# A change to a kernel

A Trainium2 kernel in raw Bass. Each change is traced through the code before it is run; then its result is given, and at the end why.

## The inputs

From the reference program:

~~~python
D_MODEL = 1024
BATCH = 1
SEQ = 256
DEPTH = 2
HEAD_DIM = 64
N_HEADS_A = 4
N_HEADS_B = 4
N_HEADS_C = 4
N_HEADS_D = 4
N_KV_D = 2
DIFF_DIM = HEAD_DIM // 2
IDX_HEADS = 8
IDX_DIM = 64
TOPK_MAX = 256
WINDOW = 128
BLOCK = 128
D_FF = 4 * D_MODEL
D_PLE = 256
ROPE_THETA = 10000.0
EPS = 1e-6
NEG_INF = -1e30
MIX_WIDTH = (N_HEADS_A + N_HEADS_B + N_HEADS_C + N_HEADS_D) * HEAD_DIM
SPLIT_WIDTHS = (
    N_HEADS_A * HEAD_DIM, N_HEADS_A * HEAD_DIM, N_HEADS_A * HEAD_DIM,
    IDX_HEADS * IDX_DIM, IDX_DIM, IDX_HEADS,
    N_HEADS_B * HEAD_DIM, N_HEADS_B * HEAD_DIM, N_HEADS_B * HEAD_DIM,
    N_HEADS_B,
    N_HEADS_C * HEAD_DIM, N_HEADS_C * HEAD_DIM, N_HEADS_C * HEAD_DIM,
    N_HEADS_D * HEAD_DIM, N_KV_D * HEAD_DIM, N_KV_D * HEAD_DIM,
)
D_IN = sum(SPLIT_WIDTHS)
D_MIX = D_MODEL
A_DIM = D_MIX // 4
A_GROUPS = 4
A_CHUNK = 128
B_HEAD_DIM = 128
B_DIM = D_MIX // 2
B_HEADS = B_DIM // B_HEAD_DIM
B_CONV = 4
B_CHUNK = 64
C_HEAD_DIM = 64
C_QBLOCK = 128
def setup_inputs(seed=0):
    out = dict(first_inputs(seed))
    for name, value in second_inputs(seed + 1).items():
        if name != "x":
            out[name + "_2"] = value
    return out
def setup_inputs(seed=0):
    import zlib
    import numpy as np
    out = dict(_drawn_inputs(seed))
    spreads = {}
    factors = {'lambda_q2': 3.304,
     'a_ln_g_2': 25.028,
     'a_ln_b_2': 28.665,
     'a_bs_2': 7.547,
     'b_norm_g_2': 14.982}
    for name, (base, spread) in spreads.items():
        noise = np.random.default_rng([zlib.crc32(name.encode()), seed]).standard_normal(out[name].shape)
        drawn = base * np.exp(spread * noise) if base else spread * noise
        out[name] = __import__('jax').numpy.asarray(drawn.astype(out[name].dtype))
    for name, factor in factors.items():
        out[name] = (out[name] * factor).astype(out[name].dtype)
    return out
~~~

## The kernel

This version passes the check below. Parts that the changes do not touch are left out, as marked.

~~~python
import math
from contextlib import ExitStack
import numpy as np
import concourse.bass as bass
from concourse import mybir
F32 = mybir.dt.float32
F32R = mybir.dt.float32r
I32 = mybir.dt.int32
U32 = mybir.dt.uint32
ALU = mybir.AluOpType
ACT = mybir.ActivationFunctionType
AX_X = mybir.AxisListType.X
P = 128
D = 1024
S = 256
NTB = S // P
KT = D // P
DEPTH = 2
# ... lines 19 to 44 left out
LEAD = 4
SLOT = 2048
HALF = FF2 // 2
JT = HALF // P
# ... lines 49 to 74 left out
    for tb in range(NTB):
# ... lines 76 to 103 left out
        self.sem, self.made, self.seen = sem, 0, {}
# ... lines 105 to 107 left out
def build(nc, at, n_const, const_d, w, out_d):
    ctx = ExitStack()
    def sb(name, shape, dt=F32):
        return ctx.enter_context(nc.sbuf_tensor(name, shape, dt))
    def sig(name):
        return Signal(ctx.enter_context(nc.semaphore(name)))
    def parts_at(name, base, o, shape):
        return nc.alloc_sbuf_tensor_at(name, shape, F32R, offset=base + 4 * o)
    def padded_to(n):
        at_ = (nc.sbuf_base + 31) // 32 * 32
        if at_ % n:
            sb(f"gap_at_{at_}", [P, -at_ % n // 4])
        assert nc.sbuf_base % n == 0, nc.sbuf_base
        return nc.sbuf_base
    LINE = 1024
    ring_base = padded_to(LINE)
    ring = sb("ring", [P, R, SLOT])
    ring_lo = parts_at("ring_lo", ring_base, 0, [P, R, SLOT])
    ring_hi = sb("ring_hi", [P, H, SLOT], F32R)
    xTh_base = padded_to(LINE)
# ... lines 128 to 133 stand in the diff
    ARENA_N = 17472
    arena_base = padded_to(LINE)
    ARENA = sb("ARENA", [P, ARENA_N])
    AT_ = sb("AT_", [P, 8, P])
    RW = sb("RW", [P, KT, NE])
    RWS = sb("RWS", [P, KT, 2 * NE], F32R)
    RWh, RWl = RWS[:, :, 0:NE], RWS[:, :, NE:]
    C = sb("C", [P, n_const])
    COLS = sb("COLS", [P, N_TAPS + 8])
    SM = sb("SM", [P, 900])
    POS = sb("POS", [P, NTB], I32)
    IDX = sb("IDX", [P, NTB, 8], U32)
    FLAG = sb("FLAG", [P, 2], I32)
    TOKEN = sb("TOKEN", [P, NTB, 2], F32R)
    ROWS = sb("ROWS", [P, 1], U32)
    rows_d = nc.dram_tensor("rows_of_x", (S, D), F32, kind="Internal").ap()
    G = ctx.enter_context(nc.psum_tensor("G", [P, 6, 512], F32))
    T = [G[:, 4 + i, :] for i in range(2)]
    Sp = ctx.enter_context(nc.psum_tensor("Sp", [P, 2, 512], F32))
# ... lines 153 to 203 left out
    MKA = parts_at("MKA", arena_base, o, [P, NTB, S])
# ... lines 205 to 210 left out
    LF = sb("LF", [P, NTB, 4])
    GL = sb("GL", [P, NTB, 4])
    BETA = sb("BETA", [P, NTB, 4])
    ROT = sb("ROT", [P, 384])
# ... lines 215 to 217 left out
    RSIN32 = ROT[:, 320:384].rearrange("p (t n) -> p t n", t=2)
    ANG = ar(0, 96).rearrange("p (t n) -> p t n", t=2)
    KK_ = ar(96, 96).rearrange("p (t n) -> p t n", t=2)
    SN = ar(192, 96).rearrange("p (t n) -> p t n", t=2)
    SH = ar(288, 96).rearrange("p (t n) -> p t n", t=2)
# ... lines 223 to 228 stand in the diff
    P2 = ar(0, NTB * 1800).rearrange("p (t n) -> p t n", t=NTB)
    A2, Z2, BA2, C2 = 0, 512, 1024, 1032
    o2 = 3600
    PAD = ar(o2, 12 * (S + 3)).rearrange("p (b s) -> p b s", b=12)
    TTN = ar(o2, 1024).rearrange("p (t n) -> p t n", t=NTB)
# ... lines 234 to 236 left out
    o2 += 12 * (S + 3)
    CV = ar(o2, 12 * S).rearrange("p (b s) -> p b s", b=12)
    o2 += 12 * S
# ... lines 240 to 254 left out
    STATE = [a.rearrange("p (h e) -> p h e", h=4) for a in (ar(o2, 512), SQ[:, 1024:1536])]
# ... lines 256 to 305 left out
    w_used = sig("w_used")
# ... lines 307 to 310 left out
    g_dve, g_act = sig("g_taken_dve"), sig("g_taken_act")
# ... lines 312 to 329 left out
    p_full, p_taken = sig("probs_transposed"), sig("probs_taken")
    c_rotated = sig("differential_heads_rotated")
    d_rotated = sig("sliding_heads_rotated")
    in_half = sig("last_columns_first_block")
    mask_made = sig("selection_mask")
# ... lines 335 to 340 stand in the diff
    m_silu, m_hb = sig("e_silu"), sig("e_hidden")
    m_tf, m_th, m_tt = sig("e_t_full"), sig("e_t_high"), sig("e_t_taken")
    m_i, m_u, m_t, m_x = sig("e_token_of_slot"), sig("e_slots_known"), sig("e_token_of_slot_taken"), sig("e_token_rows")
    x_stored = sig("rows_of_x_stored")
    m_p, m_g, m_gd, m_ga = sig("e_slots"), sig("e_gathered"), sig("e_gather_taken_dve"), sig("e_gather_taken_act")
# ... lines 346 to 350 left out
    n_use = {"pe": 0, "dve": 0, "act": 0}
# ... lines 352 to 379 left out
    assert sorted(x for ch in IN_CHUNKS for x in ch) == [(0, 512), (512, 768), (768, 1280), (1280, 1792), (1792, 2304), (2304, 2816), (2816, 3328), (3328, D_IN)]
# ... lines 381 to 406 left out
    def slot_cols_of(buf, slot, width):
        return buf[:, slot, 0:4 * width].rearrange("p (k n) -> p k n", k=4)
# ... lines 409 to 411 left out
    def _(sp):
# ... lines 413 to 431 left out
        for tb in range(NTB):
            sp.dma_start(X[:, tb, :], w["x"][0, tb * P:(tb + 1) * P, :]).then_inc(x_loaded[tb].sem, 16)
        for n, use in enumerate(TILES):
# ... lines 435 to 437 left out
            if n >= R:
                sp.wait_ge(w_used.sem, n - R + 1)
# ... lines 440 to 446 left out
        def expert(i, e):
            ds = bass.ds(e, 1)
            for j in range(UNITS_E):
                u, c0 = j % KT, HALF * (j // (2 * KT) % 2)
                sp.wait_ge(w_used.sem, i * UNITS_E + (U0 + j - KT + 1))
# ... lines 452 to 457 left out
        sp.wait_ge(w_used.sem, U0)
# ... lines 459 to 465 left out
        for q, (tb, cs) in enumerate([(0, slice(0, D)), (1, slice(0, D // 2)), (1, slice(D // 2, D))]):
# ... lines 467 to 486 left out
    DOT_LAST = [XN[:, 0, 0:512], XN[:, 1, 512:1024]]
# ... lines 488 to 501 left out
    def prob_bank(u, kb):
        return G[:, 0, :] if kb == 1 and u >= NU - 2 else T[0]
    def half_bank(tb, half):
        return G[:, 1, :] if tb == 1 and half == 1 else T[0]
    HIGH_AT = (2, 3, 5, 6)
    LOW_AT = (2, 4)
    LOW_MID = (5,)
    LOW_HALVES = (6, 7)
    COLS_AT = (2, 3)
# ... lines 511 to 517 stand in the diff
    def _(pe):
        n_t, n_x, n_p = [0, 0], [0, 0], [0, 0]
        t_free = [None, None]
        made = {"dve": 0, "act": 0}
        need = [(0, 0)] * 4
        def weights():
            n = n_use["pe"]
            n_use["pe"] += 1
            pe.wait_ge(w_lo.sem, n + 1)
            return n % H, n % R
        def weights_high():
            n = n_use["pe"]
            n_use["pe"] += 1
            pe.wait_ge(w_hi.sem, n + 1)
            return n % H, n % R, n
        def weights_low(slots):
            pe.wait_ge(w_lo.sem, slots[2] + 1)
        def product_high(out, ah, al, bh, bl, start, stop, **kw):
            pe.matmul(out, ah, bh, start=start, stop=False, **kw)
            return pe.matmul(out, al, bh, start=False, stop=False, **kw)
        def product_low(out, ah, al, bh, bl, start, stop, **kw):
            return pe.matmul(out, ah, bl, start=False, stop=stop, **kw)
        def product(out, ah, al, bh, bl, start, stop, **kw):
            pe.matmul(out, ah, bh, start=start, stop=False, **kw)
            pe.matmul(out, ah, bl, start=False, stop=False, **kw)
            return pe.matmul(out, al, bh, start=False, stop=stop, **kw)
        def banks_free(banks):
            d, a = max(need[b][0] for b in banks), max(need[b][1] for b in banks)
            if d:
                pe.wait_ge(g_dve.sem, d)
            if a:
                pe.wait_ge(g_act.sem, a)
        def chunk_made(banks, by, times=1):
# ... lines 551 to 554 left out
        def bank_free_t(i):
            if t_free[i]:
                pe.wait_ge(t_free[i][0].sem, t_free[i][1])
# ... lines 558 to 570 left out
        def token_transposes(src, tb, ready):
            for i in range(2):
                ready(tb)
                transposes(i, [(T[i][:, k * P:(k + 1) * P], src[:, tb, (4 * i + k) * P:(4 * i + k + 1) * P]) for k in range(4)], parts=True)
        def cols_tile(slots, j, tb, width, bank, groups=range(4), product=product):
            bh, bl = slot_cols_of(ring_hi, slots[0], width), slot_cols_of(ring_lo, slots[1], width)
# ... lines 577 to 581 left out
        def rows_tile(slots, m, ah, al, k0, n, tb, out, groups=range(4), product=product):
            bh, bl = slot_rows_of(ring_hi, slots[0], m), slot_rows_of(ring_lo, slots[1], m)
# ... lines 584 to 592 left out
        def lead(src, ready, part, banks_of, slots_per_half, tail, after_first=None, ahead=1):
            slots = []
# ... lines 595 to 620 left out
            for j in range(LEAD):
                if j == 0:
                    bank_free_t(0)
                if j == slots_per_half:
                    bank_free_t(1)
                banks_free(banks_of(j, 1))
                if j == 2 and slots_per_half == 1:
                    low(3)
                if j == LEAD - 1 and tail:
                    part(slots[j], j, 1, range(1), product)
                    tail()
                    last = part(slots[j], j, 1, range(1, 4), product)
                else:
                    last = part(slots[j], j, 1, range(4), product)
                last.then_inc(w_used.sem, 1)
        def first_cols(src, ready, widths, by, times=1, by2=None, ahead=1):
            lead(src, ready, lambda slots, j, tb, groups, product: cols_tile(slots, j % 2, tb, widths[j // 2], 2 * (j // 2) + tb, groups, product),
                 lambda j, tb: [2 * (j // 2) + tb], 1, None, None, ahead)
            for q in range(2):
                chunk_made([2 * q, 2 * q + 1], by2 if q and by2 else by, times)
        def chunk_cols(width, banks, by):
            banks_free(banks)
            for j in range(2):
                slots = weights()
                for tb in range(NTB):
                    last = cols_tile(slots, j, tb, width, banks[tb])
                last.then_inc(w_used.sem, 1)
            chunk_made(banks, by)
# ... lines 649 to 657 stand in the diff
                last.then_inc(w_used.sem, 1)
                if t < len(behind):
                    behind[t]()
            all_evacuated()
            slots = []
            for tb in range(NTB):
# ... lines 664 to 669 stand in the diff
                        tail()
                    last = rows_tile(slots[j], 2, ah, al, k0, 2 * n_tiles, tb, g_of(tb), range(1 if tb and j == LEAD - 1 else 0, 4))
                    if tb:
                        last.then_inc(w_used.sem, 1)
                    elif j == LEAD - 1:
                        last.then_inc(g_half.sem, 1)
            tokens_made(by)
        def product_tokens(src, ready, by, tail, after_first=None):
            lead(src, ready, lambda slots, j, tb, groups, product: rows_tile(slots, 2, xTh, xTl, 2 * j, KT, tb, g_of(tb), groups, product),
                 lambda j, tb: [2 * tb, 2 * tb + 1], 2, tail, after_first)
            tokens_made(by)
        pe.wait_ge(c_loaded[0].sem, 16)
        for l in range(DEPTH):
            def xn_block(tb):
                pe.wait_ge(xn_ready.sem, xn_ready.next("pe"))
            def x_block(tb):
                pe.wait_ge(d2pe.sem, d2pe.next("pe"))
            if l == 0:
                token_transposes(XN, 0, xn_block)
            first_cols(XN, xn_block, [512, 512], ("act",), NTB, ahead=2)
# ... lines 690 to 710 left out
            for i in range(2, 5):
                b = 2 * (i % 2)
                banks_free([b, b + 1])
                for j in range(2):
                    slots = weights()
                    for tb in range(NTB):
                        last = cols_tile(slots, j, tb, 512, b + tb)
                    last.then_inc(w_used.sem, 1)
# ... lines 719 to 744 left out
            def last_columns(j, tb):
                bank = Sp[:, j // 2, :] if tb else G[:, 2 - 2 * (j // 2), :]
                width = widths[j // 2]
                bh, bl = slot_cols_of(ring_hi, last_cols[j][0], width), slot_cols_of(ring_lo, last_cols[j][1], width)
                toks = slice(tb * P, (tb + 1) * P)
                for k in range(4):
                    kk = 4 * (j % 2) + k
                    last = product(bank[:, 0:width], xTh[:, kk, toks], xTl[:, kk, toks], bh[:, k, :], bl[:, k, :], kk == 0, kk == KT - 1)
                if tb:
                    last.then_inc(w_used.sem, 1)
# ... lines 755 to 823 left out
            def out_rows(j, tb, groups=range(4)):
                if len(out_slots) == j:
                    out_slots.append(weights())
                bh, bl = slot_rows_of(ring_hi, out_slots[j][0], 2), slot_rows_of(ring_lo, out_slots[j][1], 2)
                toks = slice(tb * P, (tb + 1) * P)
                dst = G[:, 2:4, :] if tb else Sp
                for q in groups:
                    k, h = q // 2, q % 2
                    kk = (2 * j + k + 4) % KT
# ... lines 833 to 845 left out
            for u in range(NU):
# ... lines 847 to 867 left out
                if u == 2:
                    last_columns(2, 1)
                    rotated_transposes(QK_C, 1, c_rotated)
                    bank_free_t(0)
# ... lines 872 to 875 left out
                if u == 4:
                    pe.wait_ge(g_act.sem, G_ACT * l + 2 * IN_N)
                    bank_free_t(0)
                    out_rows(0, 0)
            made["act"] += NTB
            out_rows(0, 1, range(2, 4)).then_inc(w_used.sem, 1)
            output_transposes(1, 0)
            out_rows(1, 1).then_inc(w_used.sem, 1)
            bank_free_t(0)
            out_rows(2, 1).then_inc(w_used.sem, 1)
            out_rows(3, 1, range(1))
            token_transposes(XN, 0, xn_block)
            out_rows(3, 1, range(1, 4)).then_inc(w_used.sem, 1)
            chunk_made([0, 1], ("dve",))
            chunk_made([2, 3], ("dve",))
            def hidden(ch):
                pe.wait_ge(hb_ready.sem, hb_ready.next("pe"))
# ... lines 893 to 911 stand in the diff
                pe.wait_ge(a2pe.sem, a2pe.next("pe"))
                last = rows_tile(embed, 2, PLETh, PLETl, 0, 2, 1, Sp)
                last.then_inc(w_used.sem, 1)
            product_tokens(X, x_block, ("act",), lambda: token_transposes(XN, 0, xn_block) if l + 1 < DEPTH else token_transposes(X, 0, x_block), embed_second)
        def dilated_logits(u):
# ... lines 917 to 920 left out
            for m in ORDER:
                p0, qb, kb, kd = mp[m][:4]
                out = (T[m // 2] if u == 0 else G[:, m // 2, :])[:, (m % 2) * nk:(m % 2 + 1) * nk]
                last = pe.matmul(out, QKT2[p0:p0 + kd, qb, u * P:(u + 1) * P], QKT2[p0:p0 + kd, kb, 0:nk], start=True, stop=True)
            last.then_inc(scores.sem, 1)
            if u == 0:
                t_free[0] = t_free[1] = (taken, taken.seen.get("pe0", 0) + 1)
            taken.next("pe0")
        def dilated_transposes(u, kb):
            if kb == 0:
                pe.wait_ge(probs.sem, probs.next("pe"))
            transposes(1, [(T[1][:, m * P:(m + 1) * P], L2[:, u, m, kb * P:(kb + 1) * P]) for m in range(4)])
        def dilated_values(u):
            bank_free_t(1)
# ... lines 935 to 940 left out
        for l in range(DEPTH):
            def chunk_dots(bank, q0):
                for i in range(8):
                    tb, h = i // 4, i % 4
                    for rows in HALVES:
                        toks = slice(tb * P + rows.start, tb * P + rows.stop)
                        last = pe.matmul(bank[rows, i * CHUNK:(i + 1) * CHUNK], CV[:, 4 + h, toks], CV[:, q0 + h, toks], start=True, stop=True,
                                         skip_group_check=True)
# ... lines 949 to 951 left out
            for q, i in enumerate(SEQ2):
                n0, n1 = IN2_CHUNKS[i]
                b = 2 * (q % 2)
                if 1 <= i <= 3:
                    banks_free([b, b + 1])
                    out = G[:, b:b + 2, :].rearrange("p b (m s) -> p (b m) s", m=2)
                    for j in range(2):
                        sh, sl = weights()
                        wh, wl = slot_cols_of(ring_hi, sh, 512), slot_cols_of(ring_lo, sl, 512)
                        for m in range(4):
                            ms_ = slice(m * P, (m + 1) * P)
# ... lines 963 to 966 left out
                        last.then_inc(w_used.sem, 1)
# ... lines 968 to 970 left out
                if i == 5:
                    pe.wait_ge(misc_loaded.sem, 16 * (DEPTH + l + 1))
# ... lines 973 to 1010 left out
                if i == 6:
                    pe.wait_ge(d2pe.sem, d2pe.next("pe"))
                    bank_free_t(0)
                    chunk_dots(T[0], 4).then_inc(pe2d.sem, 1)
# ... lines 1015 to 1031 left out
            chunk_dots(T[1], 0).then_inc(pe2d.sem, 1)
# ... lines 1033 to 1081 left out
            for n in range(2 * NTB):
                tb, half = n // 2, n % 2
                rows = slice(half * CHUNK, (half + 1) * CHUNK)
                if n:
                    for h in range(H2):
                        last = pe.matmul(G[rows, 0, h * P:(h + 1) * P], WTs[:, half, tb * 4 + h, :], STATE[n % 2][:, h, :], start=True, stop=True,
                                         skip_group_check=True)
# ... lines 1089 to 1117 left out
            if l == 0:
                def hidden2(ch):
                    pe.wait_ge(hb_ready.sem, hb_ready.next("pe"))
# ... lines 1121 to 1131 left out
                pe.wait_ge(hb_ready.sem, hb_ready.seen["pe"] + 1)
# ... lines 1133 to 1162 left out
        pe.matmul(COUNTS[:, 8:16], ones, ANY[:, 0, :], start=False, stop=True, skip_group_check=True).then_inc(pe2d.sem, 1)
# ... lines 1164 to 1192 left out
        def expert_pe(i, first=False):
            def columns_e(j):
# ... lines 1195 to 1199 left out
                last.then_inc(w_used.sem, 1)
# ... lines 1201 to 1206 left out
            def down_e(hf, c0, c1):
                hi8, lo8 = (a[:, :, :].rearrange("p u n -> p (u n)") for a in (e_hi, e_lo))
                for c_ in range(c0, c1):
# ... lines 1210 to 1212 left out
                    kk = hf * JT + k
                    last = product(Sp[:, h, :], hEh[:, kk, :], hEl[:, kk, :], hi8[:, o_:o_ + 512], lo8[:, o_:o_ + 512],
                                   kk == 0, kk == FT2 - 1)
                    if (o_ + 512) // HALF > o_ // HALF:
                        last.then_inc(w_used.sem, 1)
# ... lines 1218 to 1271 left out
    def _(act):
# ... lines 1273 to 1275 left out
        def high_parts(upto):
            while n_hi[0] < min(upto, U0):
# ... lines 1278 to 1282 left out
                if n >= H:
                    act.wait_ge(w_used.sem, n - H + 1)
                nc.scalar.activation(ring_hi[:, n % H, 0:m], ring[:, n % R, 0:m], ACT.Copy).then_inc(w_hi.sem, 1)
        def met(n, ahead=H - 1):
            n_use["act"] += n
            high_parts(n_use["act"] + ahead)
        def full(n, ahead=H - 1):
            met(n, ahead)
            act.wait_ge(w_used.sem, n_use["act"])
# ... lines 1292 to 1294 left out
        def evac(dst):
            t1()
            n = dst.free_size()
            nc.scalar.activation(dst, T[1][:, 0:n].rearrange("p (k s) -> p k s", k=dst.shape[1]), ACT.Copy).then_inc(t_taken[1].sem, 1)
        def high_evac(i, dst, bank=None):
            n_x[i] += 1
            act.wait_ge(x_full[i].sem, n_x[i])
            nc.scalar.activation(dst, (T[i] if bank is None else bank)[:, :].rearrange("p (k s) -> p k s", k=dst.shape[1]), ACT.Copy).then_inc(x_hi[i].sem, 1)
# ... lines 1303 to 1310 left out
        def mean_square(src, tb):
            nc.scalar.activation(XN[:, tb, :], src, ACT.Square, scale=D ** -0.5, accum_out=ssq[:, tb:tb + 1]).then_inc(s_ssq.sem, 1)
        def block_sum(tb):
            if tb == 0:
                act.wait_ge(g_half.sem, g_half.next("act"))
            else:
                act.wait_ge(w_used.sem, n_use["act"])
        def mean_square_of_product(tb, src=G):
# ... lines 1319 to 1334 left out
        def heads_evac(dst, bank=T[0]):
            act.wait_ge(p_full.sem, p_full.next("act"))
            n = dst.free_size()
            nc.scalar.activation(dst, bank[:, 0:n].rearrange("p (k s) -> p k s", k=dst.shape[1]), ACT.Copy).then_inc(p_taken.sem, 1)
# ... lines 1339 to 1348 left out
        for l in range(DEPTH):
# ... lines 1350 to 1361 left out
            def columns_taken(i, tb, src):
# ... lines 1363 to 1366 left out
                last.then_inc(g_act.sem, 1)
# ... lines 1368 to 1420 left out
            act.wait_ge(w_used.sem, n_use["act"] + 2)
            columns_taken(5, 1, Sp[:, 0, :])
            n_used = n_use["act"]
            for u in range(NU):
                for kb in range(UNITS[u][2] + 1):
                    heads_evac(PT[:, kb, :, :], prob_bank(u, kb))
                if u in HIGH_AT:
                    met(1, LEAD)
                if u == 5:
                    high_evac_half(xTh[:, 0:4, 0:P])
                if u == 8:
                    high_evac(0, xTh[:, 4:8, P:2 * P], half_bank(1, 1))
                if u == 2:
                    heads_evac(QKT[:, QK_C:QK_C + 4, P:2 * P])
                if u == 3:
                    heads_evac(QKT[:, QK_D:QK_D + 4, P:2 * P])
                    high_evac_half(xTh[:, 4:8, 0:P])
                if u + 2 < NU:
                    exps(u + 2)
                if u == 3:
                    act.wait_ge(w_used.sem, n_used + 4)
                    columns_taken(6, 1, Sp[:, 1, :])
            def mixed(tb):
                mean_square_of_product(tb, G if tb else Sp)
                if tb == 0:
# ... lines 1446 to 1459 stand in the diff
            mean_square_of_product(0)
            met(0, 1)
            block_evac(0)
            met(0, 2)
            mean_square_of_product(1)
            act.wait_ge(pe2a.sem, pe2a.next("act"))
            nc.scalar.activation(PLR[:, 0, :], Sp[:, :, :].rearrange("p b n -> p (b n)"), ACT.Copy).then_inc(a2pe.sem, 1)
            met(1, 3)
            act.wait_ge(w_used.sem, n_use["act"])
            nc.scalar.activation(PLR[:, 1, :], Sp[:, :, :].rearrange("p b n -> p (b n)"), ACT.Copy).then_inc(a2d.sem, 1)
            met(0, 4)
            block_evac(1)
            def gate(tb):
                block_sum(tb)
                nc.scalar.activation(XN[:, tb, :], G[:, 2 * tb:2 * tb + 2, :].rearrange("p b n -> p (b n)"), ACT.Sigmoid).then_inc(g_act.sem, 1)
                if tb == 0 and l + 1 < DEPTH:
                    met(0, 1)
            if l + 1 < DEPTH:
# ... lines 1478 to 1485 left out
        for l in range(DEPTH):
# ... lines 1487 to 1514 left out
            for q, i in enumerate(SEQ2):
                n0, n1 = IN2_CHUNKS[i]
                b = 2 * (q % 2)
                if i == 4:
# ... lines 1519 to 1522 left out
                    act.wait_ge(w_used.sem, n_use["act"])
                else:
                    full(2)
                if i in (0, 4):
# ... lines 1527 to 1529 left out
                    last.then_inc(g_act.sem, 1)
                elif i <= 3:
                    nc.scalar.activation(PAD[:, 4 * (i - 1) + 2:4 * i, 3:], G[:, b + 1, :].rearrange("p (m s) -> p m s", m=2), ACT.Copy).then_inc(g_act.sem, 1)
                else:
                    o_ = BA2 + (n0 - 2560)
                    nc.scalar.activation(P2[:, 1, o_:o_ + n1 - n0], G[:, b + 1, 0:n1 - n0], ACT.Copy).then_inc(g_act.sem, 1)
# ... lines 1536 to 1557 left out
            for lv in range(1, LEVELS):
# ... lines 1559 to 1566 left out
                elif lv == NTB + 1:
# ... lines 1568 to 1570 left out
            nc.scalar.activation(WTs[:, :, :, :], Sp[:, :, :].rearrange("p c (i t) -> p c i t", i=8), ACT.Copy).then_inc(a2pe.sem, 1)
# ... lines 1572 to 1584 left out
            met(0, LEAD)
            block_evac(1)
            met(4, 1)
            block_evac(0)
            if l == 0:
                met(0, LEAD)
                block_evac(1)
                for ch in range(NCH2 + 1):
# ... lines 1593 to 1599 stand in the diff
                        high_evac((ch - 1) % 2, hT2h[:, 2 * ch - 2:2 * ch, :])
                met(FT2 // 2, 1)
                block_evac(0)
                met(0)
        block_evac(1)
        def first_tokens(half):
# ... lines 1606 to 1609 left out
            nc.scalar.activation(xgTh[:, 4 * half:4 * half + 4, :], G[:, 3 + half, :].rearrange("p (k j) -> p k j", k=4), ACT.Copy).then_inc(r_h.sem, 1)
        def gather_act(i):
            act.wait_ge(m_g.sem, i + 1)
            nc.scalar.activation(xgTh[:, :, :], G[:, 0:2, :].rearrange("p b (k j) -> p (b k) j", k=4), ACT.Copy).then_inc(m_ga.sem, 1)
        def result(n):
            act.wait_ge(w_used.sem, n * UNITS_E + U0)
            nc.scalar.activation(YBh[:, :], Sp[:, :, :].rearrange("p b n -> p (b n)"), ACT.Copy).then_inc(m_yh.sem, 1)
        def expert_act(i, first=False):
            def high_part(j):
                u = j % KT
                act.wait_ge(e_slot[u].sem, i * (16 * UNITS_E // KT) + 16 * (j // KT + 1))
                act.wait_ge(w_used.sem, i * UNITS_E + (U0 + j - KT + 1))
                nc.scalar.activation(e_hi[:, u, :], e_raw[:, u, :], ACT.Copy).then_inc(w_hi.sem, 1)
            def gates(hf):
                act.wait_ge(w_used.sem, i * UNITS_E + (U0 + (2 * hf + 1) * KT))
                nc.scalar.activation(HSe, G[:, 0:3, :].rearrange("p b n -> p (b n)")[:, 0:HALF], ACT.Silu).then_inc(m_silu.sem, 1)
            def hidden_e(hf):
                act.wait_ge(m_tf.sem, i * 2 + (hf + 1))
                src = G[:, 3:6, :].rearrange("p b (q t) -> p (b q) t", q=4)[:, 0:JT, :]
                nc.scalar.activation(hEh[:, hf * JT:(hf + 1) * JT, :], src, ACT.Copy).then_inc(m_th.sem, 1)
# ... lines 1630 to 1649 left out
        act.wait_ge(w_used.sem, U0)
# ... lines 1651 to 1659 left out
        act.wait_ge(w_used.sem, n_all * UNITS_E + U0)
        for h in range(2):
            nc.scalar.activation(YBh[:, h * 512:(h + 1) * 512], Sp[:, h, :], ACT.Copy).then_inc(z_h.sem, 1)
# ... lines 1663 to 1669 left out
    def _(dve):
# ... lines 1671 to 1673 left out
        def do(ins, s=None):
            step(dve, ins, s or dstep)
        def low_parts(upto):
            while n_lo[0] < min(upto, U0):
# ... lines 1678 to 1681 left out
                v.tensor_tensor(ring_lo[:, n % R, cs], ring[:, n % R, cs], ring_hi[:, n % H, cs].bitcast(F32), ALU.subtract).then_inc(w_lo.sem, 1)
# ... lines 1683 to 1691 left out
        def met(n, ahead=H - 1):
            n_use["dve"] += n
            low_parts(n_use["dve"] + ahead)
        def full(n, ahead=H - 1):
            met(n, ahead)
            dve.wait_ge(w_used.sem, n_use["dve"])
        def low_evac(i, dst, high, bank=None):
            n_x[i] += 1
            dve.wait_ge(x_hi[i].sem, n_x[i])
            v.tensor_tensor(dst, (T[i] if bank is None else bank)[:, :].rearrange("p (k s) -> p k s", k=dst.shape[1]), high.bitcast(F32), ALU.subtract).then_inc(x_taken[i].sem, 1)
        def block_sum(tb):
            if tb == 0:
                dve.wait_ge(g_half.sem, g_half.next("dve"))
            else:
                dve.wait_ge(w_used.sem, n_use["dve"])
# ... lines 1707 to 1713 left out
        def block_evac(tb):
            for i in range(2):
                ks, toks = slice(4 * i, 4 * i + 4), slice(tb * P, (tb + 1) * P)
# ... lines 1717 to 1732 left out
        def g_tokens(tb, src=G):
            return src[:, 2 * tb:2 * tb + 2, :].rearrange("p b n -> p (b n)")
        def normed_product(tb, gain, src=G):
# ... lines 1736 to 1800 left out
        for l in range(DEPTH):
# ... lines 1802 to 1837 left out
            for i in range(5):
# ... lines 1839 to 1847 left out
                dve.wait_ge(g_act.sem, l * G_ACT + 2 * (i + 1))
# ... lines 1849 to 1915 left out
            def low_evac_half(half, tb):
                ks, toks = slice(4 * half, 4 * half + 4), slice(tb * P, (tb + 1) * P)
                low_evac(0, xTl[:, ks, toks], xTh[:, ks, toks], half_bank(tb, half))
            def between(u):
# ... lines 1920 to 1925 left out
                if u in LOW_AT:
                    met(1, LEAD)
# ... lines 1928 to 1933 left out
            for u in range(NU):
# ... lines 1935 to 1942 left out
                if u in LOW_MID:
                    met(1, LEAD)
                if u in LOW_HALVES:
                    low_half(LOW_HALVES.index(u))
                    n_use["dve"] += LOW_HALVES.index(u)
# ... lines 1948 to 1962 stand in the diff
            g_half.next("dve")
            normed_product(0, VEC[:, 0, :])
            added_to_x(0, d2pe)
            met(0, 1)
            block_evac(0)
            met(0, 2)
            normed_product(1, VEC[:, 0, :])
            added_to_x(1, d2pe)
            met(1, 4)
            block_evac(1)
# ... lines 1973 to 1979 stand in the diff
            else:
                met(4, 0)
                g_half.next("dve")
                gated_embedding(0)
                added_to_x(0, d2pe)
# ... lines 1985 to 1996 left out
        def centred(src, tb, gain):
            do(v.scalar_tensor_tensor(src[:, tb, :], src[:, tb, :], mv[:, tb, 0:1], gain, ALU.subtract, ALU.mult))
        def post_norm(f_of, ready, dst, s, gains_no, s_out=d2p, s_back=p2d, between=None):
            for tb in range(NTB):
                ready(tb)
                do(v.scalar_tensor_tensor(XN[:, tb, :], X[:, tb, :], ALPHA, f_of(tb), ALU.mult, ALU.add), g_dve if s is d2pe else None)
                moments(XN, tb, D, s_out)
                if tb == 0:
                    dve.wait_ge(vec_loaded[0].sem, 16 * gains_no)
                centred(XN, tb, VEC[:, 0, :])
# ... lines 2007 to 2020 left out
        for l in range(DEPTH):
# ... lines 2022 to 2066 left out
            for q, i in enumerate(SEQ2):
# ... lines 2068 to 2087 left out
                dve.wait_ge(w_used.sem, n_use["dve"])
# ... lines 2089 to 2093 left out
                dve.wait_ge(g_act.sem, DEPTH * G_ACT + l * len(IN2_CHUNKS) + q + 1)
# ... lines 2095 to 2140 left out
            for lv in range(1, LEVELS):
# ... lines 2142 to 2150 left out
                if 2 <= lv <= NTB + 1:
# ... lines 2152 to 2157 left out
                    if tb == 0:
                        dve.wait_ge(g_act.sem, DEPTH * G_ACT + (l + 1) * len(IN2_CHUNKS))
# ... lines 2160 to 2173 left out
            for n in range(2 * NTB):
# ... lines 2175 to 2182 left out
                if n < 2 * NTB - 1:
                    dve.wait_ge(pe2d.sem, pe2d.next("dve"))
                    behind = STATE[(n + 1) % 2]
# ... lines 2186 to 2209 left out
            if l == 0:
                block_evac(1)
                met(0, LEAD)
                for ch in range(NCH2 + 1):
# ... lines 2214 to 2218 left out
                    if ch:
                        ks = slice(2 * ch - 2, 2 * ch)
# ... lines 2221 to 2241 left out
        def slots(i):
# ... lines 2243 to 2245 left out
        def tokens_low():
            v.tensor_tensor(xgTl[:, :, :], G[:, 0:2, :].rearrange("p b (k j) -> p (b k) j", k=4), xgTh[:, :, :].bitcast(F32), ALU.subtract).then_inc(m_gd.sem, 1)
# ... lines 2248 to 2269 left out
        def first_tokens(half):
            dve.wait_ge(r_h.sem, half + 1)
            hs = slice(4 * half, 4 * half + 4)
            v.tensor_tensor(xgTl[:, hs, :], G[:, 3 + half, :].rearrange("p (k j) -> p k j", k=4), xgTh[:, hs, :].bitcast(F32),
                            ALU.subtract).then_inc(m_gd.sem if half else r_l.sem, 1)
        def result_low():
            v.tensor_tensor(YBl[:, :], Sp[:, :, :].rearrange("p b n -> p (b n)"), YBh[:, :].bitcast(F32), ALU.subtract).then_inc(m_y.sem, 1)
# ... lines 2277 to 2283 left out
        def expert_dve(i, first=False):
            def low_part(j):
                u = j % KT
                dve.wait_ge(w_hi.sem, i * UNITS_E + (U0 + j + 1))
                v.tensor_tensor(e_lo[:, u, :], e_raw[:, u, :], e_hi[:, u, :].bitcast(F32), ALU.subtract).then_inc(w_lo.sem, 1)
            def gated_e(hf):
                dve.wait_ge(m_silu.sem, i * 2 + (hf + 1))
                dve.wait_ge(w_used.sem, i * UNITS_E + (U0 + (2 * hf + 2) * KT))
# ... lines 2292 to 2294 left out
            def hidden_e(hf):
                dve.wait_ge(m_th.sem, i * 2 + (hf + 1))
                src = G[:, 3:6, :].rearrange("p b (q t) -> p (b q) t", q=4)[:, 0:JT, :]
                ks = slice(hf * JT, (hf + 1) * JT)
                v.tensor_tensor(hEl[:, ks, :], src, hEh[:, ks, :].bitcast(F32), ALU.subtract).then_inc(m_tt.sem, 1)
# ... lines 2300 to 2344 left out
        for tb in range(NTB):
            do(v.scalar_tensor_tensor(ACC[:, tb, :], X[:, tb, :], ALPHA, ACC[:, tb, :], ALU.mult, ALU.add))
        for h in range(2):
            cs = slice(h * 512, (h + 1) * 512)
            dve.wait_ge(z_h.sem, h + 1)
            v.tensor_tensor(YBl[:, cs], Sp[:, h, :], YBh[:, cs].bitcast(F32), ALU.subtract).then_inc(z_l.sem, 1)
# ... lines 2351 to 2359 left out
        dve.wait_ge(vec_loaded[0].sem, 16 * 4 * DEPTH)
# ... lines 2361 to 2369 left out
    def _(pool):
        g = nc.gpsimd
        def load(dst, src, s=loaded):
# ... lines 2373 to 2393 left out
        def asked(dst, src, n, s_in=d2p, s_out=p2d):
# ... lines 2395 to 2414 left out
        for l in range(DEPTH):
# ... lines 2416 to 2433 left out
            pool.wait_ge(g_act.sem, l * G_ACT + 10)
            differential(0)
            pool.wait_ge(g_act.sem, l * G_ACT + 11)
            sliding(0)
            differential(1)
            pool.wait_ge(g_act.sem, l * G_ACT + 13)
# ... lines 2440 to 2453 left out
        for l in range(DEPTH):
# ... lines 2455 to 2475 left out
            if l == DEPTH - 1:
                for tb in range(NTB):
                    pool.dma_start(rows_d[tb * P:(tb + 1) * P, :], X[:, tb, :]).then_inc(x_stored.sem, 16)
# ... lines 2479 to 2519 left out
~~~

## The check

Each version is built for the chip and then run in the instruction-level simulator with its race detector on. The run must end, and the outputs must be finite and agree with the reference within bounds. A version can fail by a data race, a semaphore race, a deadlock, NaN or inf, wrong values, a read of memory that it has not written, or a refusal by the build. The simulator fills memory that was never written with NaN and refuses most reads of bytes that still belong to an earlier tile.

## Change 1, to the kernel above

~~~diff
--- before.py
+++ after.py
@@ -128,6 +128,8 @@
     xTh = sb("xTh", [P, KT, S], F32R)
     xTl_base = padded_to(LINE)
     xTl = sb("xTl", [P, KT, S], F32R)
+    assert xTl_base == xTh_base + 4 * KT * S
+    xT = nc.alloc_sbuf_tensor_at("xT", [P, 2, KT, S], F32R, offset=xTh_base)
     X = sb("X", [P, NTB, D])
     XN = sb("XN", [P, NTB, D])
     VEC = sb("VEC", [P, 2, D])
@@ -223,6 +225,7 @@
     hTh = parts_at("hTh", arena_base, 0, [P, 32, S])
     hTl = parts_at("hTl", arena_base, 32 * S, [P, 32, S])
     HB = XN[:, :, :].rearrange("p b (t n) -> p b t n", t=NTB)
+    HBT = XN[:, :, :].rearrange("p b (m s) -> p b m s", m=4)
     PLETh = parts_at("PLETh", arena_base, 64 * S, [P, 2, S])
     PLETl = parts_at("PLETl", arena_base, 66 * S, [P, 2, S])
     PLR = ar(0, NTB * D).rearrange("p (t n) -> p t n", t=NTB)
@@ -335,6 +338,9 @@
     cd_ready = sig("differential_and_sliding_outputs")
     idx_s, idx_taken = sig("index_dots"), sig("index_dots_taken")
     silu_ready, hb_ready = sig("silu_ready"), sig("hidden_ready")
+    h_full, h_side = sig("hidden_half_full"), sig("hidden_low_products_copied")
+    h_added, h_made = sig("hidden_sums_taken"), sig("hidden_squared")
+    h_hi, h_lo = sig("hidden_high"), sig("hidden_low")
     out_done = sig("out_written")
     m_flag, f_out, f_r, f_p = sig("overflow_flag"), sig("result_ready"), sig("final_dve"), sig("final_pool")
     e_slot = [Signal(ctx.enter_context(nc.semaphore(f"e_slot{i}"))) for i in range(KT)]
@@ -511,7 +517,8 @@
     CHOOSE_AT = (0, 1, 1, 2, 2, 2)
     assert sum(CHOOSE_AT) == N_CHOOSE
     IN_N = len(IN_CHUNKS)
-    G_ACT = 2 * IN_N + 8 + NTB
+    N_HT = 6
+    G_ACT = 2 * IN_N + 2 + NTB
     N_LOADED = 16 * 13
     N_ROWS = 16 * 2
     @block.tensor
@@ -649,9 +656,11 @@
         def tokens_made(by):
             for tb in range(NTB):
                 chunk_made([2 * tb, 2 * tb + 1], by)
-        def product_rows(ah, al, n_tiles, by, behind, tail):
+        def product_rows(ah, al, n_tiles, by, behind, tail, rows_made=None):
             banks_free(range(4))
             for t in range(n_tiles - LEAD):
+                if rows_made:
+                    rows_made(t)
                 slots = weights()
                 for tb in range(NTB):
                     last = rows_tile(slots, 2, ah, al, 2 * t, 2 * n_tiles, tb, g_of(tb))
@@ -664,6 +673,8 @@
                 for j in range(LEAD):
                     k0 = 2 * (n_tiles - LEAD + j)
                     if tb == 0:
+                        if rows_made:
+                            rows_made(n_tiles - LEAD + j)
                         slots.append(weights())
                     elif j == LEAD - 1:
                         rows_tile(slots[j], 2, ah, al, k0, 2 * n_tiles, tb, g_of(tb), range(1))
@@ -893,19 +904,46 @@
                 for j in range(2):
                     transposes(j, [(T[j][:, k * 256 + tb * P:k * 256 + tb * P + P],
                                     HB[:, ch % 2, tb, (2 * j + k) * P:(2 * j + k + 1) * P]) for k in range(2) for tb in range(NTB)], parts=True)
-            for ch in range(8):
-                b = 2 * (ch % 2)
-                if ch > 1:
-                    chunk_cols(512, [b, b + 1], ("act",))
-                elif ch == 0:
-                    first_cols(XN, xn_block, [512, 512], ("act",), ahead=2)
-                if ch:
-                    hidden(ch - 1)
+            def hidden_bank(ch, m):
+                return G[:, m, :] if ch % 2 == 0 else T[m] if m < 2 else Sp[:, m - 2, :]
+            def hidden_columns(ch, j):
+                slots = weights()
+                bh, bl = slot_cols_of(ring_hi, slots[0], 512), slot_cols_of(ring_lo, slots[1], 512)
+                for m in range(4):
+                    ms_ = slice(m * P, (m + 1) * P)
+                    out = hidden_bank(ch, m)
+                    if j == 0 and m % 2 == 0:
+                        if ch == 2:
+                            banks_free([m, m + 1])
+                        elif ch == 3:
+                            bank_free_t(0)
+                            bank_free_t(1)
+                        else:
+                            pe.wait_ge(h_added.sem, 2 * (N_HT * l + ch - 4) + m // 2 + 1)
+                    for k in range(4):
+                        kk = 4 * j + k
+                        pe.matmul(out.rearrange("p (w s) -> p w s", w=2), bh[:, k, ms_], xT[:, :, kk, :], start=kk == 0, stop=False, skip_group_check=True)
+                        last = pe.matmul(out[:, 0:S], bl[:, k, ms_], xTh[:, kk, :], start=False, stop=kk == KT - 1, skip_group_check=True)
+                    if j == 1 and m == 1:
+                        last.then_inc(h_full.sem, 1)
+                last.then_inc(w_used.sem, 1)
+            first_cols(XN, xn_block, [512, 512], ("act",), ahead=2)
+            hidden(0)
+            for ch in range(2, 8):
+                for j in range(2):
+                    hidden_columns(ch, j)
+                    if (ch, j) == (2, 0):
+                        hidden(1)
+            pe.wait_ge(h_added.sem, 2 * (N_HT * (l + 1) - 1))
+            t_free[0] = t_free[1] = (h_added, 2 * N_HT * (l + 1) - 1)
+            def hidden_made(t):
+                if t >= 4:
+                    pe.wait_ge(h_lo.sem, 2 * N_HT * l + t - 3)
             def own_embedding():
                 pe.wait_ge(misc_loaded.sem, 16 * (l + 1))
                 transposes(0, [(T[0][:, k * 256 + tb * P:k * 256 + tb * P + P], PLE[:, tb, k * P:(k + 1) * P])
                                for k in range(2) for tb in range(NTB)], parts=True)
-            product_rows(hTh, hTl, 16, ("dve",), (lambda: hidden(7), own_embedding), lambda: token_transposes(X, 0, x_block))
+            product_rows(hTh, hTl, 16, ("dve",), (own_embedding,), lambda: token_transposes(X, 0, x_block), hidden_made)
             embed = weights()
             rows_tile(embed, 2, PLETh, PLETl, 0, 2, 0, Sp).then_inc(pe2a.sem, 1)
             def embed_second():
@@ -1446,14 +1484,35 @@
                     high_evac_half(xTh[:, 0:4, P:2 * P])
                     met(0, 1)
             normed_in(4, mixed)
+            n_up = n_use["act"]
+            def hidden_side(ch):
+                for m in range(2):
+                    if m == 0:
+                        act.wait_ge(h_full.sem, N_HT * l + ch - 1)
+                    else:
+                        act.wait_ge(w_used.sem, n_up + 2 * (ch + 1))
+                    src = (G[:, 2 * m:2 * m + 2, :] if ch % 2 == 0 else Sp[:, :, :] if m else G[:, 4:6, :])[:, :, S:2 * S]
+                    nc.scalar.activation(HBT[:, ch % 2, 2 * m:2 * m + 2, :], src, ACT.Copy).then_inc(h_side.sem, 1)
+            def hidden_high(ch):
+                for m in range(2):
+                    act.wait_ge(h_made.sem, 2 * (N_HT * l + ch - 2) + m + 1)
+                    nc.scalar.activation(hTh[:, 4 * ch + 2 * m:4 * ch + 2 * m + 2, :], HBT[:, ch % 2, 2 * m:2 * m + 2, :], ACT.Copy).then_inc(h_hi.sem, 1)
             for ch in range(9):
-                if ch < 8:
+                if ch < 2:
                     full(2)
                     b = 2 * (ch % 2)
                     nc.scalar.activation(HB[:, ch % 2, :, :], G[:, b:b + 2, :], ACT.Relu).then_inc(g_act.sem, 1)
-                if ch:
+                if ch > 2:
+                    hidden_side(ch - 1)
+                if 2 <= ch < 8:
+                    met(1)
+                if ch in (1, 2):
                     for j in range(2):
                         high_evac(j, hTh[:, 4 * ch - 4 + 2 * j:4 * ch - 2 + 2 * j, :])
+                if ch > 2:
+                    hidden_high(ch - 1)
+                if 2 <= ch < 8:
+                    met(1)
             met(1)
             high_evac(0, PLETh[:, :, :])
             met(15, 0)
@@ -1593,7 +1652,7 @@
                     if ch < NCH2:
                         full(2)
                         if ch >= 2:
-                            act.wait_ge(hb_ready.sem, 8 * DEPTH + ch - 1)
+                            act.wait_ge(hb_ready.sem, 2 * DEPTH + ch - 1)
                         b = 2 * (ch % 2)
                         nc.scalar.activation(HS[:, ch % 2, :, :], G[:, b:b + 2, 0:CH2], ACT.Silu).then_inc(silu_ready.sem, 1)
                     if ch:
@@ -1948,15 +2007,35 @@
                 out(u)
                 between(u)
             normed_in(4, lambda tb: normed_product(tb, VEC[:, 0, :], G if tb else Sp), VEC[:, 1, :], lambda: low_evac_half(0, 1))
+            def hidden_sums(ch):
+                for m in range(2):
+                    dve.wait_ge(h_side.sem, 2 * (N_HT * l + ch - 2) + m + 1)
+                    src = (G[:, 2 * m:2 * m + 2, :] if ch % 2 == 0 else Sp[:, :, :] if m else G[:, 4:6, :])[:, :, 0:S]
+                    hb = HBT[:, ch % 2, 2 * m:2 * m + 2, :]
+                    do(v.tensor_tensor(hb, src, hb, ALU.add), h_added)
+                    do(v.scalar_tensor_tensor(hb, hb, 0.0, hb, ALU.max, ALU.mult), h_made)
+            def hidden_low(ch):
+                for m in range(2):
+                    dve.wait_ge(h_hi.sem, 2 * (N_HT * l + ch - 2) + m + 1)
+                    ks = slice(4 * ch + 2 * m, 4 * ch + 2 * m + 2)
+                    v.tensor_tensor(hTl[:, ks, :], HBT[:, ch % 2, 2 * m:2 * m + 2, :], hTh[:, ks, :].bitcast(F32), ALU.subtract).then_inc(h_lo.sem, 1)
             for ch in range(9):
-                if ch < 8:
+                if ch < 2:
                     met(2)
                     dve.wait_ge(g_act.sem, l * G_ACT + 2 * IN_N + ch + 1)
                     do(v.tensor_tensor(HB[:, ch % 2, :, :], HB[:, ch % 2, :, :], HB[:, ch % 2, :, :], ALU.mult), hb_ready)
-                if ch:
+                if ch > 2:
+                    hidden_sums(ch - 1)
+                if 2 <= ch < 8:
+                    met(1)
+                if ch in (1, 2):
                     for j in range(2):
                         ks = slice(4 * ch - 4 + 2 * j, 4 * ch - 2 + 2 * j)
                         low_evac(j, hTl[:, ks, :], hTh[:, ks, :])
+                if ch > 2:
+                    hidden_low(ch - 1)
+                if 2 <= ch < 8:
+                    met(1)
             met(1)
             low_evac(0, PLETl[:, :, :], PLETh[:, :, :])
             met(15, 0)
@@ -1973,7 +2052,7 @@
             def gated_embedding(tb):
                 if tb == 0:
                     dve.wait_ge(a2d.sem, a2d.next("dve"))
-                dve.wait_ge(g_act.sem, l * G_ACT + 2 * IN_N + 8 + 1 + tb)
+                dve.wait_ge(g_act.sem, l * G_ACT + 2 * IN_N + 2 + 1 + tb)
                 do(v.tensor_tensor(XN[:, tb, :], XN[:, tb, :], PLR[:, tb, :], ALU.mult))
             if l + 1 < DEPTH:
                 normed_in(4, gated_embedding, VEC[:, 1, :])
~~~

### Trace

1. Hunks in order.
- `xT` [P,2,KT,S] F32R is allocated at `xTh_base`, over `xTh` and `xTl`.
- `HBT` views XN as [P,2,4,256], the same bytes as `HB`.
- New semaphores: `h_full`, `h_side`, `h_added`, `h_made`, `h_hi`, `h_lo`.
- `N_HT = 6`; `G_ACT` has 2 Relu increments per layer instead of 8.
- `product_rows` gains the hook `rows_made`.
- PE: chunks 2..7 come from `hidden_columns`, into G0..3 (even ch) or T0, T1, Sp0, Sp1 (odd ch); `t_free` is set to `h_added`.
- ACT: `hidden_side`, `hidden_high`.
- ACT: the `hb_ready` base goes from 8*DEPTH to 2*DEPTH.
- DVE: `hidden_sums`, `hidden_low`.
- `gated_embedding` waits on the new `g_act` count.

2. The alias. `xTh` takes 4*8*256 = 8192 bytes per partition, a multiple of `LINE`, so no gap is inserted and the assert holds. `xT[:,0]` is `xTh`, `xT[:,1]` is `xTl`. Both are written under their own names by `high_evac`/`low_evac` and already consumed by `first_cols` before the first `xT` read on PE. Is a read under a second name refused? The kernel writes `ring` by DMA and reads those bytes through `ring[...]` while `ring_lo` overwrites them and PE reads `ring_lo`: there each read uses the name last written. `xT` is never written under its name. How the simulator attributes these bytes is not in the printed lines; this stays a moderate open risk of a refused read.

3. Matmul operands. `out` is one bank, [128,2,256] = 512 fp32 columns, within the one-bank limit of the Trainium skill, "PSUM — Partial Sum Buffer". Stationary `bh[:, k, ms_]` is 128x128, moving `xT[:, :, kk, :]` is 512 elements. `start=kk == 0` occurs once per bank; the `bl` matmul adds into columns 0:256 whose bits the first matmul set. Columns 0:256 hold wh·xh + wl·xh, columns 256:512 hold wh·xl, and DVE sums them: the three terms of `product`. Bank m holds hidden feature 512ch+128m+p, matching `hTh[:, 4*ch+m, :]`. `max(hb,0)*hb` equals the squared Relu. `tensor_tensor(hb, src, hb)` has one PSUM input.

4. PE bank waits, l=0.
- ch 2, m=0: `banks_free([0,1])`, `g_act` for Relu 0; m=2: Relu 1.
- ch 3: `bank_free_t` covers T after `hidden(1)`. Sp's last readers are `mixed(0)` and `normed_product`, which precede `xn_ready` for block 0, on which PE waited.
- ch 4, m=0: `h_added` ≥ 1, the add of ch 2 half 0. m=2: ≥ 2. ch 5: 3, 4. ch 7: 7, 8. The add for (ch,m) is increment 2(ch-2)+m+1, so ch-2's adds are the ones named. The add follows `h_side`, so the ACT read of the bank is covered too.
- After the loop `h_added` ≥ 10 frees G0..3 (ch 6). `t_free` = 11 frees T (ch 7 half 0). Sp is next written by `embed`, after `hidden_made(15)` waited `h_lo` ≥ 12.

5. ACT reads of PSUM. `h_full` ≥ 6l+ch-1: for ch 2 that is 1, incremented on the last matmul of bank 1 at j=1; matmuls complete in program order per the Trainium skill, "TensorE: Matmul & The Clock Gate". PE is then in banks 2, 3, distinct from 0, 1. For m=1, `w_used` ≥ `n_up + 2*(ch+1)`. `normed_in(4, mixed)` counts the out-projection's 4 tiles; the loop adds 16, then 1+15 for the down product. `full(2)` at ch=0 waits n_up+2, so chunk ch ends at n_up+2(ch+1). The count matches.

6. `hidden_made`: tile t uses rows 2t, 2t+1. t=4 is rows 8, 9, ch 2 half 0, `h_lo` 1 = t-3. t=15 gives 12. Rows 0..7 come from the transposes; rows 4..7 are written before `bank_free_t` at ch 3 passes.

7. HBT reuse, first overwrite. `hidden_side(2)` writes XN[:,0], read by `hidden(0)` transposes on PE and by the DVE square. `h_full` 1 follows those transposes in PE order, and they followed `hb_ready`. `hidden_side(3)` follows `hidden(1)` the same way. These close.

8. HBT reuse, later overwrites. `hidden_side(4)` m=0 writes `HBT[:,0,0:2]`. Its previous readers are `hidden_high(2)` on ACT and `hidden_low(2)` on DVE. Is ACT ordered after `hidden_low(2)`? Its explicit wait is `h_full` ≥ 3, and PE before that waited `h_added` ≥ 2, which DVE raises before `hidden_low(2)`. So no direct edge exists. Indirect paths:
- ACT iteration ch=4 ran `hidden_side(3)`, `met(1)`, `hidden_high(3)`, which waits `h_made` ≥ 3 and 4. These come from `hidden_sums(3)` in DVE iteration 4, issued after `hidden_low(2)` in iteration 3.
- So later DVE instructions completed before ACT's write. `hidden_low` increments `h_lo` without `do`, and DVE does not wait on it. The DVE queue is strict FIFO per the Trainium skill, "PSUM — Partial Sum Buffer", with several instructions between. Whether the detector takes a later completion on DVE as covering the earlier read is not printed, nor is `step`.
- ACT's own read in `hidden_high(2)` completed before `h_hi`, but ACT itself waits on no such count; the path ACT→`h_hi`→DVE `hidden_low(2)` wait→`hidden_sums(3)`→`h_made`→ACT closes it fully.
The same chain holds for ch 5, 6, 7. The DVE read rests on in-order completion only.

9. Deadlock. Let weight n be counted from n_up; chunk ch uses 2ch, 2ch+1. ACT in iteration 3 waits in `hidden_side(2)` for tile 5 done, having issued high parts up to 6+H-1 in iteration 2. DVE issued low parts to 6+H-1 in iteration 2 as well, so tile 5 is available. ACT's `met` may block on `w_used` ≥ n-H+1: the last high part in iteration 2 is n = 6+H-2, needing `w_used` ≥ 5, tile (2,0) done. In iteration 2 ACT does `met(1)` (needs `w_used` ≥ 4), `high_evac`, `met(1)` (≥ 5). `hidden(1)` comes after tile (2,0), which needs Relu 0, 1 and weight 4, issued by iteration 1. Iteration 3: after `hidden_side(2)` `w_used` = 6; `met` needs 6; `hidden_high(2)`; `met` needs 7, tile (3,0), which needs T taken, done in DVE iteration 2. Iteration 4's second `met` needs 9, tile (4,0), needing `h_added` 2 from DVE iteration 3. No cycle forms.

10. Counts. `g_act` per layer: 2*IN_N + 2 Relu + NTB gates, as `G_ACT`; PE's `made["act"]` drops six `chunk_cols` likewise. `hb_ready` gets 2 per layer, so the base 2*DEPTH is right. The removed `hidden(7)` carried `bank_free_t` waits that `t_free` replaces. XN's next writer, `mean_square_of_product(0)`, follows `g_half`, after `h_lo` ≥ 12.

11. Weighing. No certain fault appears. Possible ones, in order met: the `xT` read under a new name, then the `HBT` overwrite. The riskiest access is `hidden_side(4)` writing over what `hidden_low(2)` reads, closed by `act.wait_ge(h_made.sem, ...)` in `hidden_high(3)`. The version is expected to pass.

Verdict before the run: it passes the check (chance of passing: 62 in 100).

### Result

The version read memory that it had not written, or went out of bounds.

~~~text
RuntimeError: Attempt to read data for sbuf tensor xT_50 (id: 12) accessed memory that's potentially conflicting with
  - xTh (line 111, 
~~~

## Trying a fix

Step 2 named this risk: `xT_50` is the read name `xT`, while the bytes were written as `xTh`, allocated through `sb`'s return on line 111; the message is cut there. The repair must give writes and reads one tensor; views of `xT` keep the single 512-column moving operand.

~~~diff
--- before.py
+++ after.py
@@ -126,9 +126,7 @@
     ring_hi = sb("ring_hi", [P, H, SLOT], F32R)
     xTh_base = padded_to(LINE)
-    xTh = sb("xTh", [P, KT, S], F32R)
-    xTl_base = padded_to(LINE)
-    xTl = sb("xTl", [P, KT, S], F32R)
-    assert xTl_base == xTh_base + 4 * KT * S
-    xT = nc.alloc_sbuf_tensor_at("xT", [P, 2, KT, S], F32R, offset=xTh_base)
+    xT = sb("xT", [P, 2, KT, S], F32R)
+    xTl_base = xTh_base + 4 * KT * S
+    xTh, xTl = xT[:, 0, :, :], xT[:, 1, :, :]
     X = sb("X", [P, NTB, D])
     XN = sb("XN", [P, NTB, D])
~~~

Evacuations and matmuls now name one tensor, so the refused read should go. The addresses and the total of 16384 bytes per partition stay the same, and `xTl_base` keeps its value. Left-out code may need a tensor handle where a view now stands. The refusal may also have hidden a race on `HBT`, where step 8 rests on DVE's order, or a wrong count. Passing is somewhat likelier than not. Chance of passing: 66 in 100.

The patched version passed the check.

The pass confirms that reads and writes through one tensor satisfy the checker; the patched version was not run on a chip. The patch leaves addresses, waits and instructions as they were, so it only quiets the check, and by the code nothing on a chip needed mending. It gives up no overlap and keeps the 512-column moving operand. `HBT` needs no such repair, being a view of `XN` itself.

## Why change 1 failed

The check's description gives the rule: most reads of bytes that still belong to an earlier tile are refused. The run shows that allocating a new name at the same offset does not by itself take them over. Before the change the operands were read under the names that the evacuations wrote, as `ring_lo` still is. The waits were the same with the alias, so by the code it does no harm on a chip and only the checker objects (not run on a chip).

The trace in hindsight. Step 2 held the fault: "`xT` is never written under its name." It then went wrong with "How the simulator attributes these bytes is not in the printed lines; this stays a moderate open risk". The check's description prints the rule, and the step's own comparison with `ring_lo` showed the difference: written under its name, then read. With no write to `xT` in the diff, the refusal does not depend on the schedule.

Step 11 repeated the error with "No certain fault appears" and ranked the `HBT` overwrite as riskiest. Those lines stand unchanged in the patched version, where the race detector raised nothing. The counts of steps 5 and 6 hold. Step 10's claim that `hidden(7)` carried `bank_free_t` waits rests on lines left out.

To carry over. When a change lays a new tensor over existing ones, here with `alloc_sbuf_tensor_at`, look for a write under the new name before its first read. If any of the bytes read were last written under an old name, expect the simulator to refuse the read, even with correct addresses and waits.
